# A change to a kernel

A Trainium2 kernel in Tile for eight cores. Each change is traced through the code before it is run; then its result is given, and at the end why.

## The inputs

From the reference program:

~~~python
D_MODEL = 1024
BATCH = 1
SEQ = 1024
DEPTH = 1
CTX_LEN = 256
GRID_W = 64
W_LRU = 1024
LRU_HEADS = 16
LRU_HEAD_DIM = W_LRU // LRU_HEADS
CONV_W = 4
LRU_C = 8.0
W_FFT = 512
FFT_GROUPS = 4
FFT_GROUP_DIM = W_FFT // FFT_GROUPS
W_POOL = 512
POOL_WINDOWS = (2, 4, 8, 16)
POOL_GROUPS = len(POOL_WINDOWS)
POOL_GROUP_DIM = W_POOL // POOL_GROUPS
N_BRANCH = 3
IN_COLS = 2 * W_LRU + 2 * W_FFT + 2 * W_POOL + N_BRANCH * D_MODEL
SPLIT_POINTS = tuple(int(v) for v in np.cumsum([W_LRU, W_LRU, W_FFT, W_FFT, W_POOL, W_POOL]))
RMS_EPS = 1e-6
POS_BASE = 10000.0
kernel_name = "hybrid_rglru_fourier_pool_dit"
_first_inputs = setup_float32
_narrow_inputs = setup_float32
~~~

The reference program's inputs, by name, type and shape, before any split over the cores:

~~~text
x: bfloat16 [1, 1024, 1024]
c: bfloat16 [1, 1024]
ctx: bfloat16 [1, 256, 1024]
c_ctx: bfloat16 [1024]
norm_g: bfloat16 [1, 1024]
ada_w: bfloat16 [1, 1024, 3072]
ada_b: bfloat16 [1, 3072]
w_in: bfloat16 [1, 1024, 7168]
conv_w: bfloat16 [1, 4, 1024]
conv_b: bfloat16 [1, 1024]
lru_wa: bfloat16 [1, 2, 16, 64, 64]
lru_ba: bfloat16 [1, 2, 1024]
lru_wx: bfloat16 [1, 2, 16, 64, 64]
lru_bx: bfloat16 [1, 2, 1024]
lru_lam: bfloat16 [1, 2, 1024]
fft_w: bfloat16 [1, 4, 128, 128]
pool_w: bfloat16 [1, 4, 128, 128]
pool_scale: bfloat16 [1, 512]
proj_a: bfloat16 [1, 1024, 1024]
proj_b: bfloat16 [1, 512, 1024]
proj_c: bfloat16 [1, 512, 1024]
w_out: bfloat16 [1, 1024, 1024]
final_g: bfloat16 [1024]
~~~

## The kernel

This version passes the check below. Parts that the changes do not touch are left out, as marked.

~~~python
import numpy as np
import ml_dtypes
import concourse.bass as bass
from concourse import mybir
from concourse.replica_groups import PhysicalAddress, get_dma_mask_from_physical, logical_to_physical_core_id
BF = mybir.dt.bfloat16
F32 = mybir.dt.float32
ACT = mybir.ActivationFunctionType
ALU = mybir.AluOpType
AX = mybir.AxisListType
ALLC = ("core_a", "core_b", "hbm")
RG = [list(range(8))]
def input_shard_spec():
    return {
        "x": (None, ALLC, None),
        "ctx": (None, ALLC, None),
        "c": (None, ALLC),
        "c_ctx": (ALLC,),
        "ada_w": (None, ALLC, None),
        "conv_w": (None, None, ALLC),
        "conv_b": (None, ALLC),
        "lru_wa": (None, None, ALLC, None, None),
# ... lines 23 to 30 left out
def _bf(a):
    return np.ascontiguousarray(a.astype(np.float32)).astype(ml_dtypes.bfloat16)
def _pos_table():
    quarter = 256
    omega = 1.0 / (10000.0 ** (np.arange(quarter, dtype=np.float64) / quarter))
    t = np.arange(1024)
    def emb(p):
        ang = p[:, None].astype(np.float64) * omega[None, :]
        return np.concatenate([np.sin(ang), np.cos(ang)], axis=-1)
    return np.concatenate([emb(t // 64), emb(t % 64)], axis=-1)
def _dft_tables():
    t0 = np.arange(256)[:, None]
    tp = (4 * np.arange(256)[None, :] + np.arange(4)[:, None]).reshape(1, 1024)
    ang = 2 * np.pi * ((t0 * tp) % 1024) / 1024.0
    tab = np.stack([np.cos(ang), -np.sin(ang)], axis=0)
    return tab.reshape(2, 2, 128, 1024).transpose(2, 0, 1, 3)
def _chan_tables():
    i = np.arange(128)
    ang = 2 * np.pi * ((i[:, None] * i[None, :]) % 128) / 128.0
    s = 1.0 / np.sqrt(1024.0 * 128.0)
    return np.stack([np.cos(ang) * s, np.sin(ang) * s, np.eye(128)], axis=1)
def _pool_tables():
# ... lines 53 to 55 left out
        lo = np.clip(pos - w // 2, 0, 1024)
# ... lines 57 to 65 left out
    return out.reshape(512, 640)
def kernel(tc, ins, outs):
    with tc.manual_schedule():
        _body(tc, ins, outs)
def _body(tc, ins, outs):
    nc = tc.nc
    out = outs[0]
    PE, V, S, G, SP = nc.tensor, nc.vector, nc.scalar, nc.gpsimd, nc.sync
# ... lines 74 to 77 left out
    chan_d = nc.inline_tensor(_bf(_chan_tables()), name="chan_tab")
    pool_d = nc.inline_tensor(_bf(_pool_tables()), name="pool_tab")
    w_in = ins["w_in"]
    def wcols(c0, n):
        return w_in[0, :, bass.ds(c0, n)].rearrange("(k p) n -> p k n", p=128)
    with (
        tc.sbuf_pool(name="sb", bufs=1) as ap,
        tc.psum_pool(name="ps1", bufs=2) as ps1,
    ):
        def small(shape=None, dtype=F32, name="small"):
            return ps1.tile(shape or [128, 512], dtype, name=name, tag="small")
        mall = ap.tile([128, 8, 32], F32, name="mall")
        PIECES = ((0,), (1,), (2,), (3,), (4, 5), (6, 7))
        xt = [ap.tile([128, len(pc), 128], BF, name=f"xt{i}") for i, pc in enumerate(PIECES)]
        ct = ap.tile([128, 8, 32], BF, name="ct")
        xr = [ap.tile([128, 8, len(pc), 128], BF, name=f"xr{i}", tag=("f0", "a1", "u5", "u6", "f1", "f2")[i]) for i, pc in enumerate(PIECES)]
        cr = ap.tile([128, 8, 8, 32], BF, name="cr", tag="a0")
        wpl = ap.tile([128, 8, 128], BF, name="wpl", tag="wpl")
        adag = ap.tile([128, 1024], BF, name="adag")
        wf = ap.tile([128, 8, 128], BF, name="wf", tag="wf")
        x_t = ap.tile([128, 1024], BF, name="x_t")
        pos_t = ap.tile([128, 1024], BF, name="pos_t")
        c_t = ap.tile([32, 1024], BF, name="c_t")
        ident = ap.tile([128, 128], BF, name="ident")
        vcb = ap.tile([128, 2], BF, name="vcb")
        vec = ap.tile([32, 128], BF, name="vec")
        vec2 = ap.tile([16, 128], BF, name="vec2")
        adaw = ap.tile([128, 2048], BF, name="adaw", tag="thr0")
        G.dma_start(out=vcb[:, 0:1], in_=ins["c"][:, :].rearrange("o p -> p o"))
        G.dma_start(out=vcb[:, 1:2], in_=ins["c_ctx"][:].unsqueeze(1))
        G.dma_start(out=ident[:], in_=chan_d[:, 2, :])
        ccm = tc.collective(replica_groups=RG, shared_outs=[mall[:], cr[:]] + [r[:] for r in xr], sems=8)
        cc = ccm.__enter__()
        SP.dma_start(out=x_t[:], in_=ins["x"][0])
        SP.dma_start(out=pos_t[:, 512:1024], in_=posc_d[:, :])
        pid_s = nc.scalar.partition_id()
        S.dma_start(out=pos_t[:, 0:512], in_=posr_d[bass.ds(pid_s * 128, 128), :])
        S.dma_start(out=adaw[:], in_=ins["ada_w"][0, :, 0:2048])
        V.memset(vec2[:], 1.0)
        ss = ap.tile([128, 3], F32, name="ss")
        V.memset(ss[:], 1.0)
        nhalf = ap.tile([128, 1], F32, name="nhalf")
        V.memset(nhalf[:], -0.5)
        pid = nc.sync.partition_id()
        grp = pid // 2
        wu = ap.tile([128, 8, 128], BF, name="wu", tag="wu")
        SP.dma_start(out=wu[:], in_=wcols(pid * 128, 128))
        SP.dma_start(out=vec[0:8, :], in_=ins["norm_g"][0].rearrange("(a b) -> a b", b=128))
        SP.dma_start(out=vec[8:32, :], in_=ins["ada_b"][0].rearrange("(a b) -> a b", b=128))
        SP.dma_start(out=c_t[:], in_=ins["ctx"][0])
        wz = ap.tile([128, 8, 128], BF, name="wz", tag="wz")
        SP.dma_start(out=wz[:], in_=wcols(pid * 128 + 1024, 128))
        SP.dma_start(out=vec2[0:4, :], in_=ins["conv_w"][0])
        SP.dma_start(out=vec2[4:5, :], in_=ins["conv_b"][:, :])
        SP.dma_start(out=vec2[5:7, :], in_=ins["lru_ba"][0])
        G.dma_start(out=vec2[7:9, :], in_=ins["lru_bx"][0])
        G.dma_start(out=vec2[9:11, :], in_=ins["lru_lam"][0])
        G.dma_start(out=vec2[13:14, 64:128], in_=ins["pool_scale"][:, :])
        bd = ap.tile([128, 4, 128], BF, name="bd")
        V.memset(bd[:], 0.0)
        upad = ap.tile([128, 1286], BF, name="upad")
        V.memset(upad[:], 0.0)
        eps_t = ap.tile([128, 1], F32, name="eps_t")
        V.memset(eps_t[:], 1e-6)
        eps_t2 = ap.tile([128, 1], F32, name="eps_t2")
        junk = ap.tile([128, 1024], BF, name="junk")
        xsb = ap.tile([128, 1024], BF, name="xsb")
        eacm = tc.psum_pool(name="ea", bufs=6)
        ea = eacm.__enter__()
        def ebank(name, dtype=BF):
            return ea.tile([128, 1024 if dtype == BF else 512], dtype, name=name, tag="ea")
        warm = small(None, F32, "warm")
        cth = ap.tile([128, 2], F32, name="cth")
        S.activation(cth[:, 0:1], nhalf[:], ACT.Tanh)
        hi, lo = slice(512, 1024), slice(0, 512)
# ... lines 153 to 157 left out
        ms = ap.tile([128, 2], F32, name="ms")
        rstd = ap.tile([128, 2], F32, name="rstd")
        csil = ap.tile([128, 2], F32, name="csil")
        V.scalar_tensor_tensor(csil[:], cth[:], 1.0, vcb[:], ALU.add, ALU.mult)
        csb = ap.tile([128, 2], BF, name="csb")
# ... lines 163 to 169 left out
        mpart = ap.tile([128, 32], F32, name="mpart")
        xn = ap.tile([128, 1024], BF, name="xn", tag="u2")
        cn = ap.tile([32, 1024], BF, name="cn", tag="u3")
# ... lines 173 to 193 left out
        vc = ap.tile([128, 48], F32, name="vc")
        g_col, adab_col = vc[:, 0:8], vc[:, 8:32]
        def to_cols(v, lo, n):
            vps = small([128, n], BF, "vps")
            PE.transpose(vps[:], v[:], ident[0:n, 0:n])
            S.activation(vc[:, lo : lo + n], vps[:], ACT.Copy)
# ... lines 200 to 206 left out
        eacm.__exit__(None, None, None)
        cc.wait_inc(cc.sems[7], nm, acquire=[mall[:]])
        mod = ap.tile([128, 32], F32, name="mod")
        m3 = mod[:].rearrange("p (j t) -> p j t", t=2)
        V.tensor_reduce(mod[:], mall[:].rearrange("p r j -> p j r"), axis=AX.X, op=ALU.add)
        V.tensor_tensor(m3, m3, adab_col[:, 0:16].unsqueeze(2).to_broadcast([128, 16, 2]), ALU.add)
        sc = ap.tile([128, 8, 2], F32, name="sc")
        V.scalar_tensor_tensor(sc[:], m3[:, 8:16], 1.0, g_col.unsqueeze(2).to_broadcast([128, 8, 2]), ALU.add, ALU.mult)
        hl = [ap.tile([128, 1024], BF, name=f"hl{k}") for k in range(8)]
        hcs = ap.tile([128, 8, 256], BF, name="hcs", tag="hcs")
        hc = [hcs[:, k, :] for k in range(8)]
        p3bcm = tc.psum_pool(name="p3b", bufs=1)
        p3 = [None, p3bcm.__enter__()]
        uzcm = tc.psum_pool(name="uz", bufs=3)
        uz = uzcm.__enter__()
        pu = [uz.tile([128, 512], F32, name=f"pu{h}", tag="uz") for h in range(2)]
        pc_ = uz.tile([128, 256], F32, name="puc", tag="uz")
        pzt = p3[1].tile([128, 1536], F32, name="pz", tag="tri")
        pz = [pzt[:, 512 * h : 512 * h + 512] for h in range(2)]
        def mod_lat(i):
            cc.wait_inc(cc.sems[i], incs[i], acquire=[xr[i][:]])
            for k in PIECES[i]:
                V.tensor_scalar(hl[k][:].rearrange("p (r t) -> p r t", t=128), xr[i][:, :, k - PIECES[i][0], :],
                                sc[:, k, 0:1], mod[:, 2 * k : 2 * k + 1], ALU.mult, ALU.add)
        def z_mm(h, k):
            PE.matmul(pz[h], wz[:, k, :], hl[k][:, 512 * h : 512 * h + 512], start=(k == 0), stop=(k == 7))
        def uz_mm(k):
            for h in range(2):
                PE.matmul(pu[h][:], wu[:, k, :], hl[k][:, 512 * h : 512 * h + 512], start=(k == 0), stop=(k == 7))
            z_mm(0, k)
# ... lines 237 to 249 left out
        el = ap.tile([128, 2], F32, name="el")
        lab = ap.tile([128, 2], F32, name="lab")
        V.scalar_tensor_tensor(lab[:], vc[:, 41:43], -1.0, vc[:, 41:43], ALU.mult, ALU.max)
        S.activation(el[:], lab[:], ACT.Exp, scale=-1.0)
        l1p = ap.tile([128, 2], F32, name="l1p")
# ... lines 255 to 258 left out
        for i in range(3, 6):
            mod_lat(i)
            for k in PIECES[i]:
                uz_mm(k)
        cc.wait_inc(cc.sems[6], ncx, acquire=[cr[:]])
        ccm.__exit__(None, None, None)
        for k in range(8):
# ... lines 266 to 274 left out
        for k in range(4, 8):
            z_mm(1, k)
        SP.dma_start(out=adag[:], in_=ins["ada_w"][0, :, 2048:3072])
        SP.dma_start(out=wf[:], in_=wcols(grp * 128 + 2048, 128))
        fw = ap.tile([128, 64], BF, name="fw")
        SP.dma_start(out=fw[:], in_=ins["fft_w"][0, 0])
        cs_t = ap.tile([128, 2, 128], BF, name="cs_t")
        SP.dma_start(out=cs_t[:], in_=chan_d[:, 0:2, :])
        wzfp = ap.tile([128, 8, 128], BF, name="wzfp")
        SP.dma_start(out=wzfp[:, :, 0:64], in_=wcols(pid * 64 + 2560, 64))
        SP.dma_start(out=wzfp[:, :, 64:128], in_=wcols(pid * 64 + 3584, 64))
# ... lines 286 to 289 left out
        SP.dma_start(out=wpl[:], in_=wcols(grp * 128 + 3072, 128))
        pw = ap.tile([128, 64], BF, name="pw")
        SP.dma_start(out=pw[:], in_=ins["pool_w"][0, 0])
        weff = ap.tile([128, 8, 192], BF, name="weff", tag="weff")
        def turn(src, tag, eng):
            tps = small([128, 8, 128], BF, "tps")
            for k in range(8):
                PE.transpose(tps[:, k, :], src[:, k, :], ident[:])
            wT = ap.tile([128, 8, 128], BF, name="wT", tag=tag)
            if eng is V:
                V.tensor_copy(wT[:], tps[:])
            else:
                S.activation(wT[:], tps[:], ACT.Copy)
            return wT
        def fold(wT, rhs, lo, n, b, eng):
            per = 512 // n
            eps = small(None, F32, "eps")
            for k in range(per):
                PE.matmul(eps[:, n * k : n * k + n], wT[:, per * b + k, :], rhs[:], start=True, stop=True)
            dst, src = weff[:, per * b : per * b + per, lo : lo + n], eps[:].rearrange("p (k n) -> p k n", n=n)
            if eng is V:
                V.tensor_copy(dst, src)
            else:
                S.activation(dst, src, ACT.Copy)
        relu = ap.tile([128, 2], F32, name="relu")
        V.tensor_scalar(relu[:], vc[:, 41:43], -1.0, 0.0, ALU.mult, ALU.max)
        bh = ap.tile([128, 4], F32, name="bh")
        V.tensor_scalar(bh[:], vc[:, 37:41], 0.5, None, ALU.mult)
        psc = ap.tile([128, 1], F32, name="psc")
        V.tensor_scalar(psc[:], vc[:, 45:46], 0.5, None, ALU.mult)
        sp = ap.tile([128, 2], F32, name="sp")
        V.tensor_tensor(sp[:], relu[:], l1p[:], ALU.add)
        Lh = ap.tile([128, 2], F32, name="Lh")
        V.tensor_scalar(Lh[:], sp[:], -4.0, None, ALU.mult)
        Lhn = ap.tile([128, 2], F32, name="Lhn")
        V.tensor_scalar(Lhn[:], sp[:], 4.0, None, ALU.mult)
        idf = ap.tile([128, 64], F32, name="idf")
# ... lines 327 to 329 left out
        tt = [ap.tile([128, 1024], BF, name=f"t{i}", tag=t) for i, t in enumerate(("sq0", "sq1", "thi1", "thi0"))]
        xc = ap.tile([128, 1280], BF, name="xc")
        def conv(o, n, q):
            w = [t[:, 0:n] for t in tt]
            for i in (0, 1):
                V.tensor_scalar(w[i], upad[:, q + i : q + i + n], vc[:, 32 + i : 33 + i], None, ALU.mult)
            S.activation(w[2], upad[:, q + 2 : q + 2 + n], ACT.Identity, bias=vc[:, 36:37], scale=vc[:, 34:35])
            V.tensor_tensor(w[0], w[0], w[1], ALU.add)
            V.tensor_scalar(w[3], upad[:, q + 3 : q + 3 + n], vc[:, 35:36], None, ALU.mult)
            V.tensor_tensor(w[2], w[2], w[3], ALU.add)
            V.tensor_tensor(xc[:, o : o + n], w[0], w[2], ALU.add)
        szl = ap.tile([128, 1024], BF, name="szl", tag="wf")
        zth = ap.tile([128, 1024], BF, name="zth", tag="zth", bufs=2)
        conv(256, 1024, 259)
        abj = ap.tile([128, 128], BF, name="abj")
        abps = small([128, 128], F32, "abps")
        PE.matmul(abps[:, 0:64], cs_t[:, 0, :], fw[:], start=True, stop=True)
        PE.matmul(abps[:, 64:128], cs_t[:, 1, :], fw[:], start=True, stop=True)
        S.activation(abj[:], abps[:], ACT.Copy)
# ... lines 349 to 351 left out
        gpart = ap.tile([128, 8], F32, name="gpart")
        S.activation(gpart[:], gps[:], ACT.Copy)
        S.activation(upad[:, 2:258], pc_[:], ACT.Copy)
        gall = ap.tile([128, 8, 8], F32, name="gall")
        wo = ap.tile([128, 8, 1024], BF, name="wo")
        yfr = ap.tile([128, 8, 128], BF, name="yfr", tag="wz")
        gr = [ap.tile([128, 8, 192], BF, name=f"gr{ph}", tag=("hcs", "gr1")[ph]) for ph in range(2)]
        yr = ap.tile([128, 8, 128], BF, name="yr", tag="wu")
        ccm = tc.collective(replica_groups=RG, shared_outs=[gall[:], wo[:], yfr[:], gr[0][:], gr[1][:], yr[:]], sems=6)
        cc = ccm.__enter__()
        n2 = cc.remote_dma_broadcast_einops(gall[:], gpart[:], remote_sem=cc.sems[0], repeat="R p f -> S p R f")
        dft = ap.tile([128, 2, 2, 1024], BF, name="dft", tag="dft")
        G.tensor_copy(dft[0:1, 0, 0, 0:8], gpart[0:1, :])
        won = ap.tile([128, 1024], BF, name="won", tag="junk")
        SP.dma_start(out=won[:], in_=ins["w_out"][0, bass.ds(pid * 128, 128), :])
        pbc = ap.tile([128, 8, 1024], BF, name="pbc")
        SP.dma_start(out=dft[:], in_=dft_d[:, :, :, :])
        pmat = ap.tile([128, 5, 128], BF, name="pmat")
        SP.dma_start(out=pmat[:], in_=pool_d[bass.ds(grp * 128, 128), :].rearrange("p (a b) -> p a b", b=128))
        wg = ap.tile([128, 8, 2, 3, 64], BF, name="wg")
        for hf in range(2):
            for g in range(3):
                SP.dma_start(out=wg[:, :, hf, g, :], in_=wcols(pid * 64 + (4096 + 1024 * g + 512 * hf), 64))
        SP.dma_start(out=pbc[0:64], in_=ins["proj_b"][0].rearrange("(r p) n -> p r n", p=64))
        SP.dma_start(out=pbc[64:128], in_=ins["proj_c"][0].rearrange("(r p) n -> p r n", p=64))
        pa = ap.tile([128, 8, 1024], BF, name="pa", tag="pa")
        SP.dma_start(out=pa[:], in_=ins["proj_a"][0].rearrange("(r p) n -> p r n", p=128))
        fg = ap.tile([128, 512], BF, name="fg")
# ... lines 380 to 382 left out
        uzcm.__exit__(None, None, None)
        p3acm = tc.psum_pool(name="p3a", bufs=1)
        p3[0] = p3acm.__enter__()
        def tri(name, slot):
            return p3[slot].tile([128, 1536], F32, name=name, tag="tri")
        conv(0, 256, 0)
        wfT = turn(wf, "u5", S)
        for h in range(2):
            hs_ = slice(512 * h, 512 * h + 512)
            S.activation(zth[:, hs_], pz[h], ACT.Tanh, scale=0.5)
        def silu_z(h):
            hs_ = slice(512 * h, 512 * h + 512)
            V.scalar_tensor_tensor(szl[:, hs_], zth[:, hs_], 1.0, pz[h], ALU.add, ALU.mult)
        zt = ap.tile([128, 8, 192], BF, name="zt")
        th, aa, TT, qq = {}, {}, {}, {}
        def zabv(t):
            p = small()
            for k in range(8):
                PE.matmul(p[:, 0:192], hl[k][:, 128 * t : 128 * t + 128], weff[:, k, :], start=(k == 0), stop=(k == 7))
            V.tensor_copy(zt[:, t, :], p[:, 0:192])
        def gmm(j):
            p = tri("gm", 0 if j == 2 else 1)
            PE.matmul(p[:, 256:512], bd[:, j, :], xc[:, 0:256], start=True, stop=True)
            for h in range(2):
                PE.matmul(p[:, 512 + 512 * h : 1024 + 512 * h], bd[:, j, :], xc[:, 256 + 512 * h : 768 + 512 * h],
                          start=True, stop=True)
            return p
        def lru_r(d):
            p = gmm(d)
            th["r", d] = ap.tile([128, 1280], F32, name=f"thr{d}", tag=f"thr{d}")
            S.activation(th["r", d][:], p[:, 256:1536], ACT.Tanh, bias=bh[:, d : d + 1], scale=0.5)
        def lru_i(d):
            p = gmm(2 + d)
            th[d] = ap.tile([128, 1280], BF, name=f"thi{d}", tag=f"thi{d}")
            S.activation(th[d][:], p[:, 256:1536], ACT.Tanh, bias=bh[:, 2 + d : 3 + d], scale=0.5)
        def lru_v(d):
            V.tensor_scalar(th[d][:], th[d][:], 1.0, None, ALU.add)
            V.tensor_tensor(th[d][:], th[d][:], xc[:], ALU.mult)
        def lru_a(d):
            aa[d] = ap.tile([128, 1280], F32, name=f"a{d}", tag=f"a{d}")
            S.activation(aa[d][:], th["r", d][:], ACT.Exp, bias=Lh[:, d : d + 1], scale=Lh[:, d : d + 1])
            qq[d] = ap.tile([128, 1280], BF, name=f"q{d}", tag=f"f{2 + d}")
            G.tensor_tensor(qq[d][:], aa[d][:], aa[d][:], ALU.mult)
        def lru_T(d):
            TT[d] = ap.tile([128, 1280], BF, name=f"T{d}", tag=f"f{d}")
            S.activation(TT[d][:], th["r", d][:], ACT.Tanh, bias=Lhn[:, d : d + 1], scale=Lhn[:, d : d + 1])
        def lru_qT(d):
            V.tensor_scalar(qq[d][:], qq[d][:], 1.0, None, ALU.add)
            V.tensor_tensor(TT[d][:], qq[d][:], TT[d][:], ALU.mult)
        gtb = ap.tile([128, 1024], BF, name="gtb", tag="u5")
        def gate_cols(h):
            p = small(None, F32, "pgt")
            for j in range(4):
                PE.matmul(p[:, 128 * j : 128 * j + 128], gcb[:, 4 * h + j, :], ident[:], start=True, stop=True)
            V.tensor_copy(gtb[:, 512 * h : 512 * h + 512], p[:])
        szfp = ap.tile([128, 1024], BF, name="szfp", tag="wpl")
        pzf = tri("pzf", 0)
        def zfp_mm(h, ks):
            for k in ks:
                PE.matmul(pzf[:, 512 * h : 512 * h + 512], wzfp[:, k, :], hl[k][:, 512 * h : 512 * h + 512],
                          start=(k == 0), stop=(k == 7))
        zfp_mm(0, range(8))
        wpT = turn(wpl, "u6", V)
        for h in range(2):
            silu_z(h)
        fold(wfT, abj, 0, 128, 0, S)
        zfp_mm(1, range(2))
        fold(wfT, abj, 0, 128, 1, V)
        zfp_mm(1, range(2, 4))
        fold(wpT, pw, 128, 64, 0, V)
        zfp_mm(1, range(4, 6))
        lru_r(0)
        zfp_mm(1, range(6, 8))
        zthf = ap.tile([128, 1024], BF, name="zth", tag="zth", bufs=2)
        S.activation(zthf[:], pzf[:, 0:1024], ACT.Tanh, scale=0.5)
        cc.wait_inc(cc.sems[0], n2, acquire=[gall[:]])
        gth = ap.tile([128, 8], F32, name="gth")
        V.tensor_reduce(gth[:], gall[:].rearrange("p r j -> p j r"), axis=AX.X, op=ALU.add)
        V.tensor_tensor(gth[:], gth[:], adab_col[:, 16:24], ALU.add)
        V.tensor_scalar(gth[:], gth[:], 0.5, None, ALU.mult)
        gcb = ap.tile([128, 8, 128], BF, name="gcb", tag="u3")
        G.tensor_copy(gcb[:], gth[:].unsqueeze(2).to_broadcast([128, 8, 128]))
        zabv(0)
        lru_a(0)
        zabv(1)
        gate_cols(0)
        lru_r(1)
        lru_T(0)
        lru_a(1)
        zabv(2)
        gate_cols(1)
        V.scalar_tensor_tensor(szfp[:], zthf[:], 1.0, pzf[:, 0:1024], ALU.add, ALU.mult)
        V.tensor_tensor(won[:], won[:], gtb[:], ALU.mult)
        zabv(3)
        lru_T(1)
        lru_i(0)
        nw = cc.remote_dma_broadcast_einops(wo[:], won[:], remote_sem=cc.sems[1], repeat="R p n -> S p R n")
        zabv(4)
        lru_i(1)
        zabv(5)
        lru_qT(0)
        zabv(6)
        zabv(7)
        Pq = ap.tile([128, 4, 128], BF, name="Pq")
        Mq = ap.tile([128, 4, 128], BF, name="Mq")
        bf = ap.tile([128, 4, 2, 128], BF, name="bf")
# ... lines 489 to 491 left out
        lru_v(0)
        V.tensor_scalar(th[1][:], th[1][:], 1.0, None, ALU.add)
        lru_qT(1)
# ... lines 495 to 499 left out
        sq, hs = [], []
        for d in range(2):
            t = ap.tile([128, 1280], BF, name=f"sq{d}", tag=f"sq{d}")
            S.activation(t[:], TT[d][:], ACT.Sqrt, scale=1.0 / 16)
            sq.append(t)
        def scan(d):
            a, v = aa[d], th[d]
            if d == 0:
                V.tensor_tensor(v[:], v[:], sq[0][:], ALU.mult)
            h = ap.tile([128, 1280], BF, name=f"h{d}", tag=f"f{2 + d}")
            if d == 0:
                V.tensor_tensor_scan(h[:], a[:], v[:], 0.0, ALU.mult, ALU.add)
            else:
                V.tensor_tensor_scan(h[:, 0:256][:, ::-1], a[:, 0:256][:, ::-1], v[:, 0:256][:, ::-1], 0.0, ALU.mult, ALU.add)
                V.tensor_tensor_scan(h[:, 256:1280][:, ::-1], a[:, 256:1280][:, ::-1], v[:, 256:1280][:, ::-1],
                                     h[:, 0:1], ALU.mult, ALU.add)
            hs.append(h)
        G.tensor_tensor(th[1][:], th[1][:], xc[:], ALU.mult)
        G.tensor_tensor(th[1][:], th[1][:], sq[1][:], ALU.mult)
        scan(0)
        gs = [ap.tile([128, 8, 192], BF, name=f"gs{ph}", tag=f"gs{ph}") for ph in range(2)]
        def gate_mm(p, ph, t):
            for k in range(8):
                for hf in range(2):
                    PE.matmul(p[64 * hf : 64 * hf + 64, :], hl[k][:, 128 * t + 64 * ph : 128 * t + 64 * ph + 64],
                              wg[:, k, hf].rearrange("p g n -> p (g n)"), start=(k == 0), stop=(k == 7))
        def gates(p, ph, t):
            for i in range(2):
                gate_mm(p[:, 192 * i : 192 * i + 192], ph, t + i)
            S.activation(gs[ph][:, t : t + 2, :], p.rearrange("p (t n) -> p t n", t=2), ACT.Tanh, scale=0.5)
        pg = tri("pg", 0)
        for i in range(3):
            for h in range(2):
                gate_mm(pg[:, 512 * i + 192 * h : 512 * i + 192 * h + 192], 0, 2 * i + h)
        yfp = ap.tile([128, 8, 128], BF, name="yfp")
        yfp2 = yfp[:].rearrange("p s t -> p (s t)")
        pf = tri("pf", 1)
        pfv = pf[:, 0:1024].rearrange("p (s r) -> p s r", s=4)
# ... lines 538 to 551 left out
        V.scalar_tensor_tensor(yfp2.rearrange("p (r s) -> p s r", s=4), pfv, psc[:],
                               szfp[:].rearrange("p (r s) -> p s r", s=4), ALU.mult, ALU.mult)
        n1 = cc.remote_dma_broadcast_einops(yfr[:], yfp[:], remote_sem=cc.sems[2], rearrange="R p s f -> s p R f")
        scan(1)
        for i in range(3):
            S.activation(gs[0][:, 2 * i : 2 * i + 2, :], pg[:, 512 * i : 512 * i + 384].rearrange("p (t n) -> p t n", t=2),
                         ACT.Tanh, scale=0.5)
        gates(small()[:, 0:384], 0, 6)
        p3acm.__exit__(None, None, None)
        p3bcm.__exit__(None, None, None)
        for t in (0, 2):
            gates(small()[:, 0:384], 1, t)
        ys = ap.tile([128, 1024], BF, name="ys", tag="xn1")
        ylr = ap.tile([128, 8, 128], BF, name="ylr", tag="weff")
# ... lines 566 to 568 left out
        n3 = cc.remote_dma_broadcast_einops(gr[0][:], gs[0][:], remote_sem=cc.sems[3], rearrange=A2A)
        n5 = cc.remote_dma_broadcast_einops(yr[:], ylr[:], remote_sem=cc.sems[5], rearrange=A2A)
        for t in (4, 6):
            gates(small()[:, 0:384], 1, t)
        n4 = cc.remote_dma_broadcast_einops(gr[1][:], gs[1][:], remote_sem=cc.sems[4], rearrange=A2A)
        for i, n, t in ((1, nw, wo), (2, n1, yfr), (3, n3, gr[0]), (5, n5, yr), (4, n4, gr[1])):
            cc.wait_inc(cc.sems[i], n, acquire=[t[:]])
# ... lines 576 to 579 left out
        def bank(name):
            return p2.tile([128, 512], F32, name=name, tag="bank")
        v8 = lambda t: t.rearrange("p (r n) -> p r n", n=64)
        def gate(g, ph):
            return gr[ph][:, :, 64 * g : 64 * g + 64]
        pbs = {}
        def proj_bc(ph):
            pbs[ph] = bank(f"pb{ph}"), bank(f"pc{ph}")
            tk = slice(64 * ph, 64 * ph + 64)
            for r in range(8):
                for hf in range(2):
                    for (pp, lo) in ((pbs[ph][0], 0), (pbs[ph][1], 64)):
                        PE.matmul(pp[64 * hf : 64 * hf + 64, :], yfr[lo : lo + 64, r, tk],
                                  pbc[lo : lo + 64, r, 512 * hf : 512 * hf + 512], start=(r == 0), stop=(r == 7))
        mb = [ap.tile([128, 8, 64], BF, name=f"mb{ph}", tag=f"mb{ph}") for ph in range(2)]
        mT = [ap.tile([128, 8, 64], BF, name=f"mT{ph}", tag=f"sq{ph}") for ph in range(2)]
        def merge_bc(ph):
            mc = ap.tile([128, 8, 64], BF, name="mc", tag="u3")
            V.scalar_tensor_tensor(mb[ph][:], gate(1, ph), 1.0, v8(pbs[ph][0][:]), ALU.add, ALU.mult)
            V.scalar_tensor_tensor(mc[:], gate(2, ph), 1.0, v8(pbs[ph][1][:]), ALU.add, ALU.mult)
            V.tensor_tensor(mb[ph][:], mb[ph][:], mc[:], ALU.add)
        def proj_a(ph):
            pya = bank("pya")
            for r in range(8):
                for hf in range(2):
                    PE.matmul(pya[64 * hf : 64 * hf + 64, :], yr[:, r, 64 * ph : 64 * ph + 64],
                              pa[:, r, 512 * hf : 512 * hf + 512], start=(r == 0), stop=(r == 7))
            ma = ap.tile([128, 8, 64], BF, name="ma", tag="u2")
            V.scalar_tensor_tensor(ma[:], gate(0, ph), 1.0, v8(pya[:]), ALU.add, ALU.mult)
            V.tensor_tensor(mb[ph][:], ma[:], mb[ph][:], ALU.add)
        def turn_m(ph):
            mtp = small([128, 8, 64], BF, "mtp")
            m2 = mb[ph][:].rearrange("p r n -> p (r n)")
            for j in range(4):
                PE.transpose(mtp[:, 2 * j : 2 * j + 2, :].rearrange("p h t -> p (h t)"), m2[:, 128 * j : 128 * j + 128], ident[:])
            V.tensor_copy(mT[ph][:], mtp[:])
        ya = ap.tile([128, 8, 2, 512], BF, name="ya", tag="pbc")
        yo = [ap.tile([128, 512], BF, name=f"yo{ph}", tag="wf" if ph else "wpl") for ph in range(2)]
        yf = [ap.tile([128, 512], BF, name=f"yf{ph}", tag=f"gs{ph}") for ph in range(2)]
        junk2 = ap.tile([128, 512], BF, name="junk2", tag="junk")
        hsum = ap.tile([128, 2, 64], F32, name="hsum")
        V.tensor_copy(hsum[:], idf[:].unsqueeze(1).to_broadcast([128, 2, 64]))
        st = ap.tile([128, 2], F32, name="st")
        ssq = ap.tile([128, 2], F32, name="ssq")
        r2 = ap.tile([128, 2], F32, name="r2")
# ... lines 625 to 629 left out
        def residual(ph):
            po[ph] = bank("po")
            for i, src in enumerate((xsb,)):
                for hf in range(2):
                    PE.matmul(po[ph][64 * hf : 64 * hf + 64, :], ident[:, 64 * ph : 64 * ph + 64],
                              src[:, 512 * hf : 512 * hf + 512], start=(i == 0), stop=False)
        def out_mm(ph, cs_):
            for c in cs_:
                j, up = c % 4, c // 4
                for hf in range(2):
                    PE.matmul(po[ph][64 * hf : 64 * hf + 64, :], mT[ph][:, 2 * j + up, :], wo[:, c, 512 * hf : 512 * hf + 512],
                              start=False, stop=(c == 7))
        def square(ph):
            S.activation(junk2[:], po[ph][:], ACT.Square, accum_out=ssq[:, ph : ph + 1])
            V.tensor_tensor(yf[ph][:], po[ph][:], fg[:], ALU.mult)
        def row_sums(ph):
            pss = small([128, 1], F32, "pss")
            PE.matmul(pss[:], hsum[:].rearrange("p a b -> p (a b)"), ssq[:, ph : ph + 1], start=True, stop=True)
            return pss
        def finish(ph, cc, pss):
            S.activation(st[:, ph : ph + 1], pss[:], ACT.Sqrt, scale=1.0 / 1024, bias=eps_t[:])
            V.reciprocal(r2[:, ph : ph + 1], st[:, ph : ph + 1])
            V.tensor_scalar(yo[ph][:], yf[ph][:], r2[:, ph : ph + 1], None, ALU.mult)
            for arm in tc.SwitchCoreId([mybir.EngineType.Pool], n=128):
                rank = arm.logical % 8
                if rank == 0:
                    if ph == 0:
                        cc.wait_entry_barrier(synchronizes=[ya[:]])
                    cc.wait_inc(cc.sems[ph], n_arr, acquire=[ya[:, :, ph, :]])
                    continue
# ... lines 660 to 668 left out
        with tc.collective(replica_groups=RG, shared_outs=[ya[:]], sems=2) as cc:
# ... lines 670 to 688 left out
~~~

## The check

Each version is built for the chip and then run in the instruction-level simulator with its race detector on. The run must end, and the outputs must be finite and agree with the reference within bounds. A version can fail by a data race, a semaphore race, a deadlock, NaN or inf, wrong values, a read of memory that it has not written, or a refusal by the build. The simulator fills memory that was never written with NaN and refuses most reads of bytes that still belong to an earlier tile. Tile gives a tile its slot at its first write; tiles of one tag take their slots in the order in which the code first writes them, while other ready work may be reordered; a deadlock over slots is found when the kernel is built.

## Change 1, to the kernel above

~~~diff
--- before.py
+++ after.py
@@ -92,9 +92,8 @@
         ct = ap.tile([128, 8, 32], BF, name="ct")
         xr = [ap.tile([128, 8, len(pc), 128], BF, name=f"xr{i}", tag=("f0", "a1", "u5", "u6", "f1", "f2")[i]) for i, pc in enumerate(PIECES)]
         cr = ap.tile([128, 8, 8, 32], BF, name="cr", tag="a0")
-        wpl = ap.tile([128, 8, 128], BF, name="wpl", tag="wpl")
         adag = ap.tile([128, 1024], BF, name="adag")
-        wf = ap.tile([128, 8, 128], BF, name="wf", tag="wf")
+        wfp = ap.tile([128, 8, 128], BF, name="wfp", tag="wf")
         x_t = ap.tile([128, 1024], BF, name="x_t")
         pos_t = ap.tile([128, 1024], BF, name="pos_t")
         c_t = ap.tile([32, 1024], BF, name="c_t")
@@ -120,6 +119,7 @@
         V.memset(nhalf[:], -0.5)
         pid = nc.sync.partition_id()
         grp = pid // 2
+        odd, evn = pid % 2, (pid + 1) % 2
         wu = ap.tile([128, 8, 128], BF, name="wu", tag="wu")
         SP.dma_start(out=wu[:], in_=wcols(pid * 128, 128))
         SP.dma_start(out=vec[0:8, :], in_=ins["norm_g"][0].rearrange("(a b) -> a b", b=128))
@@ -272,14 +272,15 @@
             z_mm(1, k)
         for k in range(8):
             PE.matmul(pc_[:], wu[:, k, :], hc[k], start=(k == 0), stop=(k == 7))
-        for k in range(4, 8):
-            z_mm(1, k)
+        z_mm(1, 4)
         SP.dma_start(out=adag[:], in_=ins["ada_w"][0, :, 2048:3072])
-        SP.dma_start(out=wf[:], in_=wcols(grp * 128 + 2048, 128))
+        SP.dma_start(out=wfp[:, :, 0:64], in_=wcols(pid * 64 + 2048, 64))
+        SP.dma_start(out=wfp[:, :, 64:128], in_=wcols(pid * 64 + 3072, 64))
         fw = ap.tile([128, 64], BF, name="fw")
         SP.dma_start(out=fw[:], in_=ins["fft_w"][0, 0])
-        cs_t = ap.tile([128, 2, 128], BF, name="cs_t")
-        SP.dma_start(out=cs_t[:], in_=chan_d[:, 0:2, :])
+        cs_t = ap.tile([128, 2, 2, 64], BF, name="cs_t")
+        for i, o in enumerate((odd, evn)):
+            SP.dma_start(out=cs_t[:, i], in_=chan_d[:, 0:2, bass.ds(o * 64, 64)])
         wzfp = ap.tile([128, 8, 128], BF, name="wzfp")
         SP.dma_start(out=wzfp[:, :, 0:64], in_=wcols(pid * 64 + 2560, 64))
         SP.dma_start(out=wzfp[:, :, 64:128], in_=wcols(pid * 64 + 3584, 64))
@@ -287,30 +288,9 @@
             hs_ = slice(64 * h, 64 * h + 64)
             SP.dma_start(out=bd[hs_, 0:2, hs_], in_=ins["lru_wa"][0, :, h].rearrange("d i j -> i d j"))
             SP.dma_start(out=bd[hs_, 2:4, hs_], in_=ins["lru_wx"][0, :, h].rearrange("d i j -> i d j"))
-        SP.dma_start(out=wpl[:], in_=wcols(grp * 128 + 3072, 128))
-        pw = ap.tile([128, 64], BF, name="pw")
-        SP.dma_start(out=pw[:], in_=ins["pool_w"][0, 0])
-        weff = ap.tile([128, 8, 192], BF, name="weff", tag="weff")
-        def turn(src, tag, eng):
-            tps = small([128, 8, 128], BF, "tps")
-            for k in range(8):
-                PE.transpose(tps[:, k, :], src[:, k, :], ident[:])
-            wT = ap.tile([128, 8, 128], BF, name="wT", tag=tag)
-            if eng is V:
-                V.tensor_copy(wT[:], tps[:])
-            else:
-                S.activation(wT[:], tps[:], ACT.Copy)
-            return wT
-        def fold(wT, rhs, lo, n, b, eng):
-            per = 512 // n
-            eps = small(None, F32, "eps")
-            for k in range(per):
-                PE.matmul(eps[:, n * k : n * k + n], wT[:, per * b + k, :], rhs[:], start=True, stop=True)
-            dst, src = weff[:, per * b : per * b + per, lo : lo + n], eps[:].rearrange("p (k n) -> p k n", n=n)
-            if eng is V:
-                V.tensor_copy(dst, src)
-            else:
-                S.activation(dst, src, ACT.Copy)
+        pw = ap.tile([128, 2, 64], BF, name="pw")
+        for i, o in enumerate((odd, evn)):
+            SP.dma_start(out=pw[64:128, i, :], in_=ins["pool_w"][0, 0, bass.ds(o * 64, 64), :])
         relu = ap.tile([128, 2], F32, name="relu")
         V.tensor_scalar(relu[:], vc[:, 41:43], -1.0, 0.0, ALU.mult, ALU.max)
         bh = ap.tile([128, 4], F32, name="bh")
@@ -338,26 +318,32 @@
             V.tensor_scalar(w[3], upad[:, q + 3 : q + 3 + n], vc[:, 35:36], None, ALU.mult)
             V.tensor_tensor(w[2], w[2], w[3], ALU.add)
             V.tensor_tensor(xc[:, o : o + n], w[0], w[2], ALU.add)
-        szl = ap.tile([128, 1024], BF, name="szl", tag="wf")
+        szl = ap.tile([128, 1024], BF, name="szl", tag="u6")
         zth = ap.tile([128, 1024], BF, name="zth", tag="zth", bufs=2)
         conv(256, 1024, 259)
-        abj = ap.tile([128, 128], BF, name="abj")
-        abps = small([128, 128], F32, "abps")
-        PE.matmul(abps[:, 0:64], cs_t[:, 0, :], fw[:], start=True, stop=True)
-        PE.matmul(abps[:, 64:128], cs_t[:, 1, :], fw[:], start=True, stop=True)
-        S.activation(abj[:], abps[:], ACT.Copy)
         gps = small([128, 8], F32, "gps")
         for j in range(8):
             PE.matmul(gps[:, j : j + 1], adag[:, 128 * j : 128 * j + 128], csb[:, 0:1], start=True, stop=True)
         gpart = ap.tile([128, 8], F32, name="gpart")
         S.activation(gpart[:], gps[:], ACT.Copy)
+        z_mm(1, 5)
+        abj = ap.tile([64, 2, 128], BF, name="abj")
+        abps = small([64, 2, 128], F32, "abps")
+        for i in range(2):
+            for j in range(2):
+                PE.matmul(abps[:, i, 64 * j : 64 * j + 64], cs_t[:, i, j, :], fw[:], start=True, stop=True)
+        S.activation(abj[:], abps[:], ACT.Copy)
+        for k in (6, 7):
+            z_mm(1, k)
         S.activation(upad[:, 2:258], pc_[:], ACT.Copy)
         gall = ap.tile([128, 8, 8], F32, name="gall")
         wo = ap.tile([128, 8, 1024], BF, name="wo")
         yfr = ap.tile([128, 8, 128], BF, name="yfr", tag="wz")
         gr = [ap.tile([128, 8, 192], BF, name=f"gr{ph}", tag=("hcs", "gr1")[ph]) for ph in range(2)]
         yr = ap.tile([128, 8, 128], BF, name="yr", tag="wu")
-        ccm = tc.collective(replica_groups=RG, shared_outs=[gall[:], wo[:], yfr[:], gr[0][:], gr[1][:], yr[:]], sems=6)
+        ub = ap.tile([128, 1024], BF, name="ub", tag="u2")
+        uo = ap.tile([128, 1024], BF, name="uo")
+        ccm = tc.collective(replica_groups=RG, shared_outs=[gall[:], uo[:], wo[:], yfr[:], gr[0][:], gr[1][:], yr[:]], sems=8)
         cc = ccm.__enter__()
         n2 = cc.remote_dma_broadcast_einops(gall[:], gpart[:], remote_sem=cc.sems[0], repeat="R p f -> S p R f")
         dft = ap.tile([128, 2, 2, 1024], BF, name="dft", tag="dft")
@@ -368,7 +354,29 @@
         SP.dma_start(out=dft[:], in_=dft_d[:, :, :, :])
         pmat = ap.tile([128, 5, 128], BF, name="pmat")
         SP.dma_start(out=pmat[:], in_=pool_d[bass.ds(grp * 128, 128), :].rearrange("p (a b) -> p a b", b=128))
+        uzcm.__exit__(None, None, None)
+        p3acm = tc.psum_pool(name="p3a", bufs=1)
+        p3[0] = p3acm.__enter__()
+        def tri(name, slot):
+            return p3[slot].tile([128, 1536], F32, name=name, tag="tri")
+        conv(0, 256, 0)
+        for h in range(2):
+            hs_ = slice(512 * h, 512 * h + 512)
+            S.activation(zth[:, hs_], pz[h], ACT.Tanh, scale=0.5)
+        for h in range(2):
+            hs_ = slice(512 * h, 512 * h + 512)
+            p = small(None, F32, "pfp")
+            for k in range(8):
+                PE.matmul(p[:], wfp[:, k, :], hl[k][:, hs_], start=(k == 0), stop=(k == 7))
+            S.activation(ub[:, hs_], p[:], ACT.Copy)
+        n_x = 0
+        for arm in tc.SwitchCoreId([mybir.EngineType.Pool], n=128):
+            dst = PhysicalAddress.from_phys(logical_to_physical_core_id(arm.logical ^ 1, arm.node_id_4), node_id=arm.node_id_4)
+            mask = get_dma_mask_from_physical(arm.pa.phys, dst.phys)
+            n_x = bin(mask).count("1")
+            cc.remote_dma(uo[:], ub[:], remote_sem=cc.sems[6], pid=dst.pnc, routing_id=dst.rid, dma_engine_mask=mask)
         wg = ap.tile([128, 8, 2, 3, 64], BF, name="wg")
+        G.tensor_copy(wg[0:1, 0, 0, 0, 0:8], ub[0:1, 1016:1024])
         for hf in range(2):
             for g in range(3):
                 SP.dma_start(out=wg[:, :, hf, g, :], in_=wcols(pid * 64 + (4096 + 1024 * g + 512 * hf), 64))
@@ -380,16 +388,6 @@
         for hf in range(2):
             ps_, cs_ = slice(64 * hf, 64 * hf + 64), slice(512 * hf, 512 * hf + 512)
             SP.dma_start(out=fg[ps_, :], in_=ins["final_g"][cs_].unsqueeze(0).to_broadcast([64, 512]))
-        uzcm.__exit__(None, None, None)
-        p3acm = tc.psum_pool(name="p3a", bufs=1)
-        p3[0] = p3acm.__enter__()
-        def tri(name, slot):
-            return p3[slot].tile([128, 1536], F32, name=name, tag="tri")
-        conv(0, 256, 0)
-        wfT = turn(wf, "u5", S)
-        for h in range(2):
-            hs_ = slice(512 * h, 512 * h + 512)
-            S.activation(zth[:, hs_], pz[h], ACT.Tanh, scale=0.5)
         def silu_z(h):
             hs_ = slice(512 * h, 512 * h + 512)
             V.scalar_tensor_tensor(szl[:, hs_], zth[:, hs_], 1.0, pz[h], ALU.add, ALU.mult)
@@ -397,11 +395,14 @@
         th, aa, TT, qq = {}, {}, {}, {}
         def zabv(t):
             p = small()
-            for k in range(8):
-                PE.matmul(p[:, 0:192], hl[k][:, 128 * t : 128 * t + 128], weff[:, k, :], start=(k == 0), stop=(k == 7))
-            V.tensor_copy(zt[:, t, :], p[:, 0:192])
+            for i in range(2):
+                ts_ = slice(128 * t + 128 * i, 128 * t + 128 * i + 128)
+                for n, u in enumerate((ub, uo)):
+                    PE.matmul(p[:, 192 * i : 192 * i + 128], u[0:64, ts_], abj[:, n, :], start=(n == 0), stop=(n == 1))
+                    PE.matmul(p[:, 192 * i + 128 : 192 * i + 192], u[64:128, ts_], pw[64:128, n, :], start=(n == 0), stop=(n == 1))
+            V.tensor_copy(zt[:, t : t + 2, :], p[:, 0:384].rearrange("p (t n) -> p t n", t=2))
         def gmm(j):
-            p = tri("gm", 0 if j == 2 else 1)
+            p = tri("gm", 0)
             PE.matmul(p[:, 256:512], bd[:, j, :], xc[:, 0:256], start=True, stop=True)
             for h in range(2):
                 PE.matmul(p[:, 512 + 512 * h : 1024 + 512 * h], bd[:, j, :], xc[:, 256 + 512 * h : 768 + 512 * h],
@@ -421,8 +422,9 @@
         def lru_a(d):
             aa[d] = ap.tile([128, 1280], F32, name=f"a{d}", tag=f"a{d}")
             S.activation(aa[d][:], th["r", d][:], ACT.Exp, bias=Lh[:, d : d + 1], scale=Lh[:, d : d + 1])
+        def lru_q(d, eng):
             qq[d] = ap.tile([128, 1280], BF, name=f"q{d}", tag=f"f{2 + d}")
-            G.tensor_tensor(qq[d][:], aa[d][:], aa[d][:], ALU.mult)
+            eng.tensor_tensor(qq[d][:], aa[d][:], aa[d][:], ALU.mult)
         def lru_T(d):
             TT[d] = ap.tile([128, 1280], BF, name=f"T{d}", tag=f"f{d}")
             S.activation(TT[d][:], th["r", d][:], ACT.Tanh, bias=Lhn[:, d : d + 1], scale=Lhn[:, d : d + 1])
@@ -435,26 +437,16 @@
             for j in range(4):
                 PE.matmul(p[:, 128 * j : 128 * j + 128], gcb[:, 4 * h + j, :], ident[:], start=True, stop=True)
             V.tensor_copy(gtb[:, 512 * h : 512 * h + 512], p[:])
+        for h in range(2):
+            silu_z(h)
+        lru_r(0)
+        lru_a(0)
         szfp = ap.tile([128, 1024], BF, name="szfp", tag="wpl")
-        pzf = tri("pzf", 0)
+        pzf = tri("pzf", 1)
         def zfp_mm(h, ks):
             for k in ks:
                 PE.matmul(pzf[:, 512 * h : 512 * h + 512], wzfp[:, k, :], hl[k][:, 512 * h : 512 * h + 512],
                           start=(k == 0), stop=(k == 7))
-        zfp_mm(0, range(8))
-        wpT = turn(wpl, "u6", V)
-        for h in range(2):
-            silu_z(h)
-        fold(wfT, abj, 0, 128, 0, S)
-        zfp_mm(1, range(2))
-        fold(wfT, abj, 0, 128, 1, V)
-        zfp_mm(1, range(2, 4))
-        fold(wpT, pw, 128, 64, 0, V)
-        zfp_mm(1, range(4, 6))
-        lru_r(0)
-        zfp_mm(1, range(6, 8))
-        zthf = ap.tile([128, 1024], BF, name="zth", tag="zth", bufs=2)
-        S.activation(zthf[:], pzf[:, 0:1024], ACT.Tanh, scale=0.5)
         cc.wait_inc(cc.sems[0], n2, acquire=[gall[:]])
         gth = ap.tile([128, 8], F32, name="gth")
         V.tensor_reduce(gth[:], gall[:].rearrange("p r j -> p j r"), axis=AX.X, op=ALU.add)
@@ -462,61 +454,37 @@
         V.tensor_scalar(gth[:], gth[:], 0.5, None, ALU.mult)
         gcb = ap.tile([128, 8, 128], BF, name="gcb", tag="u3")
         G.tensor_copy(gcb[:], gth[:].unsqueeze(2).to_broadcast([128, 8, 128]))
-        zabv(0)
-        lru_a(0)
-        zabv(1)
-        gate_cols(0)
+        cc.wait_inc(cc.sems[6], n_x, acquire=[uo[:]])
+        zfp_mm(0, range(6))
         lru_r(1)
         lru_T(0)
+        zfp_mm(0, range(6, 8))
+        lru_q(0, V)
+        zfp_mm(1, range(8))
+        zthf = ap.tile([128, 1024], BF, name="zth", tag="zth", bufs=2)
+        S.activation(zthf[:], pzf[:, 0:1024], ACT.Tanh, scale=0.5)
         lru_a(1)
-        zabv(2)
+        lru_T(1)
+        lru_q(1, G)
+        lru_i(0)
+        lru_qT(0)
+        for t in range(0, 8, 2):
+            zabv(t)
+        gate_cols(0)
         gate_cols(1)
         V.scalar_tensor_tensor(szfp[:], zthf[:], 1.0, pzf[:, 0:1024], ALU.add, ALU.mult)
-        V.tensor_tensor(won[:], won[:], gtb[:], ALU.mult)
-        zabv(3)
-        lru_T(1)
-        lru_i(0)
-        nw = cc.remote_dma_broadcast_einops(wo[:], won[:], remote_sem=cc.sems[1], repeat="R p n -> S p R n")
-        zabv(4)
-        lru_i(1)
-        zabv(5)
-        lru_qT(0)
-        zabv(6)
-        zabv(7)
         Pq = ap.tile([128, 4, 128], BF, name="Pq")
         Mq = ap.tile([128, 4, 128], BF, name="Mq")
         bf = ap.tile([128, 4, 2, 128], BF, name="bf")
         V.tensor_tensor(Pq[:], zt[:, 0:4, 0:128], zt[:, 4:8, 0:128], ALU.add)
         V.tensor_tensor(bf[:, 0], Pq[:, 0:2], Pq[:, 2:4], ALU.add)
         V.tensor_tensor(bf[:, 2], Pq[:, 0:2], Pq[:, 2:4], ALU.subtract)
-        lru_v(0)
-        V.tensor_scalar(th[1][:], th[1][:], 1.0, None, ALU.add)
-        lru_qT(1)
+        V.tensor_tensor(won[:], won[:], gtb[:], ALU.mult)
         G.tensor_tensor(Mq[:], zt[:, 0:4, 0:128], zt[:, 4:8, 0:128], ALU.subtract)
         G.tensor_tensor(bf[:, 1, :, 0:64], Mq[:, 0:2, 0:64], Mq[:, 2:4, 64:128], ALU.subtract)
         G.tensor_tensor(bf[:, 1, :, 64:128], Mq[:, 2:4, 0:64], Mq[:, 0:2, 64:128], ALU.add)
         G.tensor_tensor(bf[:, 3, :, 0:64], Mq[:, 0:2, 0:64], Mq[:, 2:4, 64:128], ALU.add)
         G.tensor_tensor(bf[:, 3, :, 64:128], Mq[:, 0:2, 64:128], Mq[:, 2:4, 0:64], ALU.subtract)
-        sq, hs = [], []
-        for d in range(2):
-            t = ap.tile([128, 1280], BF, name=f"sq{d}", tag=f"sq{d}")
-            S.activation(t[:], TT[d][:], ACT.Sqrt, scale=1.0 / 16)
-            sq.append(t)
-        def scan(d):
-            a, v = aa[d], th[d]
-            if d == 0:
-                V.tensor_tensor(v[:], v[:], sq[0][:], ALU.mult)
-            h = ap.tile([128, 1280], BF, name=f"h{d}", tag=f"f{2 + d}")
-            if d == 0:
-                V.tensor_tensor_scan(h[:], a[:], v[:], 0.0, ALU.mult, ALU.add)
-            else:
-                V.tensor_tensor_scan(h[:, 0:256][:, ::-1], a[:, 0:256][:, ::-1], v[:, 0:256][:, ::-1], 0.0, ALU.mult, ALU.add)
-                V.tensor_tensor_scan(h[:, 256:1280][:, ::-1], a[:, 256:1280][:, ::-1], v[:, 256:1280][:, ::-1],
-                                     h[:, 0:1], ALU.mult, ALU.add)
-            hs.append(h)
-        G.tensor_tensor(th[1][:], th[1][:], xc[:], ALU.mult)
-        G.tensor_tensor(th[1][:], th[1][:], sq[1][:], ALU.mult)
-        scan(0)
         gs = [ap.tile([128, 8, 192], BF, name=f"gs{ph}", tag=f"gs{ph}") for ph in range(2)]
         def gate_mm(p, ph, t):
             for k in range(8):
@@ -527,10 +495,12 @@
             for i in range(2):
                 gate_mm(p[:, 192 * i : 192 * i + 192], ph, t + i)
             S.activation(gs[ph][:, t : t + 2, :], p.rearrange("p (t n) -> p t n", t=2), ACT.Tanh, scale=0.5)
-        pg = tri("pg", 0)
-        for i in range(3):
-            for h in range(2):
-                gate_mm(pg[:, 512 * i + 192 * h : 512 * i + 192 * h + 192], 0, 2 * i + h)
+        units = [(ph, t) for ph in range(2) for t in (0, 2, 4, 6)]
+        for u in units[0:2]:
+            gates(small()[:, 0:384], *u)
+        lru_i(1)
+        lru_qT(1)
+        lru_v(0)
         yfp = ap.tile([128, 8, 128], BF, name="yfp")
         yfp2 = yfp[:].rearrange("p s t -> p (s t)")
         pf = tri("pf", 1)
@@ -549,30 +519,55 @@
             PE.matmul(ppv[:, 2 * b : 2 * b + 2, 32 * t : 32 * t + 32], zt[:, j, 128:192],
                       pmat[:, v, :].rearrange("p (r s) -> p s r", s=4)[:, 2 * b : 2 * b + 2, :],
                       start=(j == max(t - 1, 0)), stop=(j == min(t + 1, 7)))
+        pg = tri("pg", 0)
+        for i, (ph, t) in enumerate(units[2:5]):
+            for h in range(2):
+                gate_mm(pg[:, 512 * i + 192 * h : 512 * i + 192 * h + 192], ph, t + h)
+        V.tensor_scalar(th[1][:], th[1][:], 1.0, None, ALU.add)
+        V.tensor_tensor(th[1][:], th[1][:], xc[:], ALU.mult)
         V.scalar_tensor_tensor(yfp2.rearrange("p (r s) -> p s r", s=4), pfv, psc[:],
                                szfp[:].rearrange("p (r s) -> p s r", s=4), ALU.mult, ALU.mult)
         n1 = cc.remote_dma_broadcast_einops(yfr[:], yfp[:], remote_sem=cc.sems[2], rearrange="R p s f -> s p R f")
+        sq, hs = [], []
+        for d in range(2):
+            t = ap.tile([128, 1280], BF, name=f"sq{d}", tag=f"sq{d}")
+            S.activation(t[:], TT[d][:], ACT.Sqrt, scale=1.0 / 16)
+            sq.append(t)
+        def scan(d):
+            a, v = aa[d], th[d]
+            if d == 0:
+                V.tensor_tensor(v[:], v[:], sq[0][:], ALU.mult)
+            h = ap.tile([128, 1280], BF, name=f"h{d}", tag=f"f{2 + d}")
+            if d == 0:
+                V.tensor_tensor_scan(h[:], a[:], v[:], 0.0, ALU.mult, ALU.add)
+            else:
+                V.tensor_tensor_scan(h[:, 0:256][:, ::-1], a[:, 0:256][:, ::-1], v[:, 0:256][:, ::-1], 0.0, ALU.mult, ALU.add)
+                V.tensor_tensor_scan(h[:, 256:1280][:, ::-1], a[:, 256:1280][:, ::-1], v[:, 256:1280][:, ::-1],
+                                     h[:, 0:1], ALU.mult, ALU.add)
+            hs.append(h)
+        G.tensor_tensor(th[1][:], th[1][:], sq[1][:], ALU.mult)
+        scan(0)
         scan(1)
-        for i in range(3):
-            S.activation(gs[0][:, 2 * i : 2 * i + 2, :], pg[:, 512 * i : 512 * i + 384].rearrange("p (t n) -> p t n", t=2),
+        for i, (ph, t) in enumerate(units[2:5]):
+            S.activation(gs[ph][:, t : t + 2, :], pg[:, 512 * i : 512 * i + 384].rearrange("p (t n) -> p t n", t=2),
                          ACT.Tanh, scale=0.5)
-        gates(small()[:, 0:384], 0, 6)
+        for u in units[5:8]:
+            gates(small()[:, 0:384], *u)
         p3acm.__exit__(None, None, None)
         p3bcm.__exit__(None, None, None)
-        for t in (0, 2):
-            gates(small()[:, 0:384], 1, t)
         ys = ap.tile([128, 1024], BF, name="ys", tag="xn1")
-        ylr = ap.tile([128, 8, 128], BF, name="ylr", tag="weff")
+        ylr = ap.tile([128, 8, 128], BF, name="ylr")
         V.tensor_tensor(ys[:], hs[0][:, 256:1280], hs[1][:, 256:1280], ALU.add)
         V.tensor_tensor(ylr[:].rearrange("p s t -> p (s t)"), ys[:], szl[:], ALU.mult)
         A2A = "R p s f -> s p R f"
         n3 = cc.remote_dma_broadcast_einops(gr[0][:], gs[0][:], remote_sem=cc.sems[3], rearrange=A2A)
         n5 = cc.remote_dma_broadcast_einops(yr[:], ylr[:], remote_sem=cc.sems[5], rearrange=A2A)
-        for t in (4, 6):
-            gates(small()[:, 0:384], 1, t)
+        nw = cc.remote_dma_broadcast_einops(wo[:, :, 0:512], won[:, 0:512], remote_sem=cc.sems[1], repeat="R p n -> S p R n")
         n4 = cc.remote_dma_broadcast_einops(gr[1][:], gs[1][:], remote_sem=cc.sems[4], rearrange=A2A)
-        for i, n, t in ((1, nw, wo), (2, n1, yfr), (3, n3, gr[0]), (5, n5, yr), (4, n4, gr[1])):
-            cc.wait_inc(cc.sems[i], n, acquire=[t[:]])
+        nw2 = cc.remote_dma_broadcast_einops(wo[:, :, 512:1024], won[:, 512:1024], remote_sem=cc.sems[7], repeat="R p n -> S p R n")
+        for i, n, t in ((2, n1, yfr[:]), (3, n3, gr[0][:]), (5, n5, yr[:]), (1, nw, wo[:, :, 0:512]), (4, n4, gr[1][:]),
+                        (7, nw2, wo[:, :, 512:1024])):
+            cc.wait_inc(cc.sems[i], n, acquire=[t])
         ccm.__exit__(None, None, None)
         S.activation(eps_t2[:], eps_t[:], ACT.Sqrt)
         p2cm = tc.psum_pool(name="p2", bufs=6)
~~~

### Trace

1. Hunks in order.
   - `wpl` is dropped and `wf` becomes `wfp` (tag "wf"). `odd, evn` come from `pid`.
   - The last four `z_mm(1, k)` are spread out.
   - `wfp` takes 64 Fourier and 64 pool columns. `cs_t` becomes [128,2,2,64].
   - `turn`, `fold` and `weff` go. `pw` becomes [128,2,64].
   - `szl` moves to tag "u6". `abj`/`abps` become 64 partitions by [2,128].
   - New `ub` (tag "u2") and `uo` (shared output); `sems=8`.
   - The `uz`/`p3a` swap moves earlier. `ub` is computed, then sent to core id^1 on `cc.sems[6]`.
   - `zabv` handles two token tiles, from `ub` and `uo`.
   - `gmm` uses slot 0 only, `pzf` slot 1. `lru_q` is split out.
   - The LRU, gate, pool and scan orders change. `ylr` gets its own tag. `wo` is sent in halves on sems 1 and 7.

2. Column halves. Core 5 has `grp` 2 and `odd` 1. Its group starts at 2*128 = 256, and its own columns start at 5*64 = 320, offset 64 in the group. `cs_t[:, 0]` takes columns `odd*64` = 64..127, the own half, and `cs_t[:, 1]` takes 0..63, the partner's. Core 4 has `odd` 0 and the mirror image. `pw[64:128, i, :]` follows the same pair. Index n=0 goes with `ub` and n=1 with `uo`, so the algebra matches the old fold: the sum of both halves is the whole group.

3. Operands. `abps[:, i, 64*j : 64*j+64]` gets M=64 from `cs_t[:, i, j, :]` and N=64 from `fw`; all four matmuls have start and stop, and nothing accumulates. Does a later `start=True` damage an earlier product? It clears bits, not data, so no. In `zabv`, `u[0:64]` meets `abj` on partitions 0..63, and `u[64:128]` meets `pw[64:128]`. Rows 0..63 of `pw` are unwritten, but nothing reads them.

4. The exchange. `ub` is written in two halves by `S.activation` before the send, and the send reads it whole. `uo` is in `shared_outs`; `cc.wait_inc(cc.sems[6], n_x, acquire=[uo[:]])` stands before the first `zabv`. Could the pair wait in a cycle? Each core issues its send before its wait, and `ub` needs only `wfp`, `hl` and PSUM space, so no remote data is needed first. `n_x` is the popcount from the last arm; whether every arm has the same count is not shown in the code, and that remains an unproved detail.

5. Semaphores. Indices 0 through 7 are used against `sems=8`. The split `wo` send uses sem 1 for columns 0:512 and sem 7 for 512:1024, each with its own wait. `won` is multiplied by `gtb` before either send. No semaphore serves two messages.

6. PSUM slots. After `uz` exits, banks are 2 small + 3 p3b + 3 p3a = 8. `pz` lives in p3b; `silu_z` reads it before `pzf` is first written there. `szfp` reads `pzf` before `pf` takes slot 1. All four `gm` tiles use slot 0, each drained by one Tanh, then `pg`. These sequences have no reversed use.

7. SBUF tags and space. `szl` takes "u6" after `xr[3]`, which `mod_lat` consumed. `ub` takes "u2" after `xn`; `ma` comes much later. `qq` and `h` still use f2 and f3 in order. `uo` adds 2048 bytes per partition and `ylr` 2048, while `weff` frees 3072; `abj` and `pw` add little. Growth is under 2 KiB.

8. Moved LRU work. `lru_v(0)` follows `lru_i(0)`; `th[1]` gets +1 after `lru_i(1)`, then the `xc` product, then `sq[1]` on G, all before `scan(1)`. `lru_q(0, V)` follows `lru_a(0)`. Every read has its writer before it.

9. `zabv` accumulation. `p` is one small tile, one 2 KiB bank. For i=0 the issue order is:
   - n=0, A: columns 0:128, `start=True`, from `ub[0:64]`.
   - n=0, B: columns 128:192, `start=True`, from `ub[64:128]`.
   - n=1, A: columns 0:128, `start=False`, from `uo[0:64]`.
   - n=1, B: columns 128:192, `start=False`, from `uo[64:128]`.

   Does B's start disturb A? The Trainium skill's PSUM page states that a first matmul clears the written bits over the whole 2 KiB bank in the quadrants written, and that a matmul without the flag overwrites where the bit is clear. Both outputs cover all 128 partitions, so all four quadrants. After B's start, columns 0:128 are clear and only 128:192 are set. The second A therefore overwrites: the own half `ub[0:64]` times `abj[:, 0]` is lost. The second B finds its bits set and adds correctly.

   For i=1 (columns 192:320 and 320:384) the same happens: A loses `ub`'s product, B is right. Data from i=0 survives, since only bits are cleared. The last call, t=6, repeats this for tiles 6 and 7.

10. Is this closed elsewhere? `gate_mm` interleaves its `hf` groups, but on partitions 0:64 and 64:128, different quadrants. `uz_mm` and `zfp_mm` use separate banks for interleaved groups. Neither shape covers `zabv`, whose groups share partitions and bank. Nothing zeroes `p` or reorders the four matmuls.

11. Effect. On a chip `zt[:, t, 0:128]` holds only the partner's half of the Fourier channel sum, finite but wrong. It flows into `Pq`, `Mq`, `bf`, the Fourier half of `yfp`, `yfr`, `proj_bc` and the output. Half the channel sum is missing for every token on every core, a large error in one of three branches.

12. A second hazard at the same lines. A contracts rows 0:64 and B rows 64:128, adjacent on TensorE and into one bank. The Trainium skill's PSUM page says different row tiles may not access the same bank at once and that software must keep them apart; queue order alone does not. `proj_bc` puts its two row halves into different banks. Whether the detector flags two matmuls of one queue is not shown by the code.

13. Weighing. The bit clearing is certain on every schedule, deterministic, and on a chip gives finite wrong numbers. The row-tile conflict in the same four matmuls is possible and would be reported as a bank conflict if the detector models it. The semaphores, slots, and indices traced show no fault. The forecast is wrong values, with a bank conflict as the main alternative.

Verdict before the run: it gives wrong values (chance of passing: 5 in 100).

### Result

The version failed with a data race.

~~~text
concourse.bass_interp.WorkerRaceCondition: Worker process crashed during simulation: 1 (exit code 1), 2 (exit code 1), 3 (exit code 1), 4 (exit code 1), 5 (exit code 1), 6 (exit code 1), 7 (exit code 1), 8 (exit code 1)
Worker 1 raised bass_rust.PsumBankConflict: PSUM bank conflict (core 0): PE WRITE(small_694) and the earlier PE WRITE(small_694) both use PSUM bank 1, partitions 0-31, and nothing orders them: the earlier instruction is PE instruction #270 and engine PE is only synchronized with PE instructions through #242. PSUM collision: two Tensor Engine matmuls from different row tiles (stationary operands at SBUF partitions 0 and 64, tiling mode 64x128) write the same PSUM bank quadrant (partitions 0-127 and 0-127) without ordering. The PE array runs different row tiles of one tiling mode concurrently; o [cut]
Prior Instruction I-695 :  PE Matmult out=[dt.float32@small_694_set:[[512, 128], [1, 128]]] in=[dt.bfloat16@abj_424_set:[[256, 64], [1, 128]], dt.bfloat16@ub_440_set:[[1024, 64], [1, 128]]] start_tensor_calc=True stop_tensor_calc=False tile_size=(64, 128) tile_position=(0, 0) ldweights=False  layer=timed_kernel
Current Instruction I-696 :  PE Matmult wait:S[DMAHW0_88]>=64 out=[dt.float32@small_694_set+128:[[512, 128], [1, 64]]] in=[dt.bfloat16@pw_379_set+8192:[[128, 64], [1, 64]], dt.bfloat16@ub_440_set+65536:[[1024, 64], [1, 128]]] start_tensor_calc=True stop_tensor_calc=False tile_size=(64, 128) tile_position=(64, 0) ldweights=False  layer=timed_kernel
Prior Instruction Traceback:
File "kernel.py", line 69, in kernel
_body(tc, ins, outs)
File "kernel.py", line 472, in _body
zabv(t)
File "kernel.py", line 401, in zabv
PE.matmul(p[:, 192 * i : 192 * i + 128], u[0:64, ts_], abj[:, n, :], start=(n == 0), stop=(n == 1))
C
~~~

## Trying a fix

Step 12 names it: in `zabv`, I-695 (`ub`, `abj`, row tile 0) and I-696 (`ub`, `pw`, row tile 64) write `small_694`, bank 1, unordered. The cut message omits step 9's bit clearing. Separate banks for the Fourier and pool products cure both; `proj_bc` already does this.

~~~diff
--- before.py
+++ after.py
@@ -395,11 +395,13 @@
         th, aa, TT, qq = {}, {}, {}, {}
         def zabv(t):
-            p = small()
+            zf = small(None, F32, "zf")
+            zp = small(None, F32, "zp")
             for i in range(2):
                 ts_ = slice(128 * t + 128 * i, 128 * t + 128 * i + 128)
                 for n, u in enumerate((ub, uo)):
-                    PE.matmul(p[:, 192 * i : 192 * i + 128], u[0:64, ts_], abj[:, n, :], start=(n == 0), stop=(n == 1))
-                    PE.matmul(p[:, 192 * i + 128 : 192 * i + 192], u[64:128, ts_], pw[64:128, n, :], start=(n == 0), stop=(n == 1))
-            V.tensor_copy(zt[:, t : t + 2, :], p[:, 0:384].rearrange("p (t n) -> p t n", t=2))
+                    PE.matmul(zf[:, 128 * i : 128 * i + 128], u[0:64, ts_], abj[:, n, :], start=(n == 0), stop=(n == 1))
+                    PE.matmul(zp[:, 64 * i : 64 * i + 64], u[64:128, ts_], pw[64:128, n, :], start=(n == 0), stop=(n == 1))
+            V.tensor_copy(zt[:, t : t + 2, 0:128], zf[:, 0:256].rearrange("p (t n) -> p t n", t=2))
+            V.tensor_copy(zt[:, t : t + 2, 128:192], zp[:, 0:128].rearrange("p (t n) -> p t n", t=2))
         def gmm(j):
             p = tri("gm", 0)
~~~

Each bank now receives one row tile, and each two-product group ends before the next start in its bank. The two live tiles fill both `small` slots; the next call waits for their copies, which wait on no later tile, so no slot cycle arises. PSUM stays at 8 banks and SBUF is unchanged. The remaining risk lies in what the first conflict hid: the pair exchange, its count `n_x`, and the left-out lines. Chance of passing: 77 in 100.

The patched version passed the check.

The pass confirms that separate `small` tiles remove the row-tile conflict and that nothing behind it fails the check; it was not run on a chip. The patch cures the fault and keeps the pair exchange and the shared projection. It gives up the second `small` slot as a spare for the next `zabv` call, and uses two copies per call instead of one.

## Why change 1 failed

The deciding rule is in the Trainium skill's PSUM page: matmuls from different row tiles may not write one bank × quadrant at once, and software must keep them apart. Before the change, each matmul of `zabv` contracted all 128 partitions, in one group per bank, so no second row tile existed.

A chip would be harmed: that page reports error 1004 measured at four or more fp32 columns for such writes (here 128 and 64), and the bit clearing would give wrong sums besides.

The trace in hindsight. Step 12 named the cause, then left it open: "Whether the detector flags two matmuls of one queue is not shown by the code." The check runs with a race detector, and step 12 had itself cited the rule that queue order does not separate row tiles. Step 13 then ranked it "possible" below wrong values. The conflict arises at the first A/B pair, long before any output is compared, and a raised conflict ends the run.

The written-bit finding of step 9 is sound by the rule it cites, but no run shows it alone. The patched version has neither fault.

Step 10 says `uz_mm` and `zfp_mm` use separate banks "for interleaved groups"; every `zfp_mm` call on half 0 stands before the first on half 1, so its groups are not interleaved, though its halves are indeed separate banks.

Step 4 says that `ub` needs "no remote data" first. That is false: `hl` is computed from `xr`, which the first collective fills from the other cores. Its conclusion stands, since that exchange does not depend on the pair exchange and no cycle arises.

To carry over. When a change splits a contraction into operands in different row tiles, such as those starting at SBUF partitions 0 and 64, check that no two row tiles of one tiling mode write one PSUM bank × quadrant with only TensorE queue order between them. Separate banks are the simple way. Rank such a conflict above wrong values, because the detector stops the run at the first pair.
